# A change to a kernel

A Trainium2 kernel in raw Bass. Each change is traced through the code before it is run; then its result is given, and at the end why.

## The inputs

From the reference program:

~~~python
D_MODEL = 1024
BATCH = 1
SEQ = 1024
DEPTH = 1
GRID_W = 64
CTX_LEN = 256
MLSTM_HEADS = 4
MLSTM_DH = 128
MLSTM_W = MLSTM_HEADS * MLSTM_DH
MLSTM_CHUNK = 64
QK_CONV = 3
N_GATES = 4 * MLSTM_HEADS
ATTN_HEADS = 8
KV_HEADS = 2
ATTN_DH = 64
ATTN_W = ATTN_HEADS * ATTN_DH
KV_W = KV_HEADS * ATTN_DH
GQA_GROUP = ATTN_HEADS // KV_HEADS
WINDOW = 128
ATTN_BLOCK = 128
ROPE_BASE = 10000.0
ROPE_AXIS_PAIRS = ATTN_DH // 4
MIX_W = MLSTM_W + ATTN_W
IN_SPLITS = (2 * MLSTM_W, 3 * MLSTM_W, 4 * MLSTM_W, 4 * MLSTM_W + N_GATES,
             4 * MLSTM_W + N_GATES + ATTN_W, 4 * MLSTM_W + N_GATES + ATTN_W + KV_W)
IN_COLS = 4 * MLSTM_W + N_GATES + ATTN_W + 2 * KV_W
D_FF = 2816
FFN_CONV = 3
EPS = 1e-6
POOL_WINDOWS = (2, 4, 8, 16)
POOL_GROUP = D_MODEL // 8
POOL_WIDTH = len(POOL_WINDOWS) * POOL_GROUP
DIL_PAIRS = ((128, 1), (512, 4), (2048, 16))
DIL_HEADS_PER_GROUP = 4
DIL_HEADS = len(DIL_PAIRS) * DIL_HEADS_PER_GROUP
DIL_HEAD_DIM = 64
REL_BUCKETS = 32
def setup_inputs(seed=0):
    out = dict(first_inputs(seed))
    for name, value in second_inputs(seed + 1).items():
        if name != "x":
            out[name + "_2"] = value
    return out
def setup_inputs(seed=0):
    import zlib
    import numpy as np
    out = dict(_drawn_inputs(seed))
    spreads = {}
    factors = {'ctx': 2.746,
     'norm_mix': 8.0,
     'norm_ffn': 7.132,
     'qk_conv_b': 64.0,
     'mlstm_norm': 8.0,
     'attn_sink': 8.0,
     'ffn_conv_b': 8.0,
     'attn_norm_g_2': 4.157,
     'pool_scale_2': 6.547,
     's5_a_re_2': 64.0,
     's5_a_im_2': 28.352,
     's5_log_dt_2': 30.144,
     's5_b_re_2': 40.448,
     's5_b_im_2': 39.688,
     's5_c_re_2': 40.776,
     's5_c_im_2': 39.776,
     'ffn_norm_g_2': 13.094,
     'final_norm_g_2': 8.019,
     'rel_bias_2': 3.092}
    for name, (base, spread) in spreads.items():
        noise = np.random.default_rng([zlib.crc32(name.encode()), seed]).standard_normal(out[name].shape)
        drawn = base * np.exp(spread * noise) if base else spread * noise
        out[name] = jnp.asarray(drawn.astype(out[name].dtype))
    for name, factor in factors.items():
        out[name] = (out[name] * factor).astype(out[name].dtype)
    return out
~~~

## The kernel

This version passes the check below. Parts that the changes do not touch are left out, as marked.

~~~python
from contextlib import ExitStack
import numpy as np
import concourse.bass as bass
from concourse import mybir
F32 = mybir.dt.float32
F32R = mybir.dt.float32r
ALU = mybir.AluOpType
ACT = mybir.ActivationFunctionType
AX = mybir.AxisListType
P = 128
D = 1024
DK = D // P
# ... lines 13 to 17 left out
BANK = 512
# ... lines 19 to 34 left out
        self.sem, self.base = sem, 0
class Chain:
    def __init__(self, sem):
        self.sem, self.eng, self.base, self.n = sem, None, 0, 0
# ... lines 39 to 69 left out
    def sem(self, name):
        sem = self.nc.alloc_semaphore(name=name)
        if not self.lasting:
            self.stage_sems.append(sem)
        return sem
# ... lines 75 to 176 left out
def load_all(c, name, pairs):
    nc = c.nc
    loaded = c.sem(name)
    with nc.Block() as block:
        @block.sync
        def _(sp):
            with nc.allow_non_contiguous_dma("small vectors, one element to a partition"):
                for dst, src in pairs:
                    sp.dma_start(dst, src).then_inc(loaded, 16)
            sp.wait_ge(loaded, 16 * len(pairs))
def col(ap):
    return ap.rearrange("(k p) -> p k", p=P)
def build(nc, io):
    with ExitStack() as ctx:
# ... lines 191 to 205 left out
        with ExitStack() as s1:
# ... lines 207 to 214 left out
            gates = TileStream(c, "ms", mlstm_jobs(io), h_hi, h_lo, 0, bufs)
            qk_saved = nc.dram_tensor("qk_saved", (P, 2 * MH, TA), F32, kind="Internal").ap()
            ahead = attention(c, io, h_hi, h_lo, xT, ident, mix_saved, qk_saved, bufs, gates)
            assert at == HID_AT
            with ExitStack() as s2:
                mixT = mlstm(c, io, gates, ahead, late, xT, ident, mix_saved, qk_saved, ada, x_saved, s2)
# ... lines 221 to 550 left out
class TileStream:
    def __init__(self, c, name, jobs, hi, lo, bank, bufs, per=3):
# ... lines 553 to 556 left out
        self.loaded = [c.sem(f"{name}_loaded{s}") for s in range(3)]
# ... lines 558 to 586 left out
    def tile_of(self, slot):
        q, j = divmod(slot, self.per)
# ... lines 589 to 592 left out
    def sp(self, sp, begun_ahead=False):
        def load(n):
            i, kh = divmod(n, 2)
            for at, view in self.jobs[i][0]:
                cols = view.shape[2]
                sp.dma_start(self.raw[:, n % 3, :].rearrange("p (k n) -> p k n", k=4)[:, :, at:at + cols],
                             view[:, 4 * kh:4 * kh + 4, :]).then_inc(self.loaded[n % 3], 16)
# ... lines 600 to 609 left out
        for slot in range(self.slots):
            n = self.tile_of(slot)
# ... lines 612 to 614 left out
    def pool(self, pool, begun_ahead=False):
        nc = self.c.nc
        def make(n):
            i, kh = divmod(n, 2)
            pool.wait_ge(self.loaded[n % 3], self.loads_to[n + 1][n % 3])
# ... lines 620 to 630 left out
        for slot in range(self.slots):
            n = self.tile_of(slot)
# ... lines 633 to 635 left out
    def pe(self, pe):
        nc, ps = self.c.nc, self.c.ps
        for slot in range(self.slots):
            q, j = divmod(slot, self.per)
# ... lines 640 to 664 left out
    def empty(self, eng, mine, slot):
        q, j = divmod(slot, self.per)
# ... lines 667 to 676 left out
    def dve(self, dve):
        for slot in range(self.slots):
            self.empty(self.c.nc.vector, True, slot)
            yield
    def act(self, act):
        for slot in range(self.slots):
            self.empty(self.c.nc.scalar, False, slot)
# ... lines 684 to 696 left out
def attention(c, io, h_hi, h_lo, scratch, ident, mix_saved, qk_saved, bufs, gates):
    nc = c.nc
    w_in = io["w_in"][0].rearrange("(k p) n -> p k n", p=P)
    with ExitStack() as tmp:
# ... lines 701 to 719 left out
        sc_ready, band_read, ctx_read, max_ready, exp_ready, t_ready, t_dve, t_c0, t_act, pv_ready, rb_ready, rb_back, y_out, gated, gate_stored = (
            c.sem("at_" + n) for n in ("scores", "band_read", "ctx_read", "max", "exp", "t", "t_dve", "t_c0", "t_act", "pv", "rb", "rb_back",
# ... lines 722 to 774 left out
        after = lambda n, chunks, slot: st_.per * (st_.first[job_of[n] + 1] + chunks) + slot
# ... lines 776 to 1000 left out
        def stream_dve(dve):
            step = c.dve.on(dve)
            for slot, _ in enumerate(st_.dve(dve)):
                if slot in conv_at:
                    x, j = conv_at[slot]
# ... lines 1006 to 1017 left out
        def stream_act(act):
            for slot, _ in enumerate(st_.act(act)):
                if slot in gate_at:
                    for m in (2 * gate_at[slot], 2 * gate_at[slot] + 1):
# ... lines 1022 to 1024 left out
        def stream_sp(sp):
# ... lines 1026 to 1030 left out
            for slot, _ in enumerate(st_.sp(sp)):
                if slot in saved_at:
                    save(saved_at[slot])
                if slot in stored_at:
                    store_gates(sp, stored_at[slot])
                if slot == dup_at:
# ... lines 1037 to 1042 left out
        with nc.Block() as block:
            @block.sync
            def _(sp):
                woven_by(first, stream_sp(sp), side_sp(sp))
                sp.wait_ge(raw_cleared, 1)
                feed.append(gates.sp(sp, begun_ahead=True))
# ... lines 1049 to 1053 left out
            def _(pool):
# ... lines 1055 to 1062 left out
                make.append(gates.pool(pool, begun_ahead=True))
# ... lines 1064 to 1076 left out
def mlstm(c, io, st, ahead, late, xT, ident, mix_saved, qk_saved, ada, x_saved, s2):
# ... lines 1078 to 1089 left out
    with ExitStack() as tmp:
# ... lines 1091 to 1134 left out
        for slot in range(st.slots):
            order += [0] + [1] * (slot >= 10)
# ... lines 1137 to 1215 left out
        def gates_act(act):
# ... lines 1217 to 1222 left out
            for slot in range(24):
                if SILU_AT <= slot < SILU_AT + 2 * MH:
                    silu(slot - SILU_AT, act)
# ... lines 1226 to 1327 left out
def product_norm(c, name, w, k_tiles, src, x, gate, first, bufs, h, gain, shift=None, outer=None, save=None, other=None, ahead=None, in_place=False, kept=None, lead=None, follow=None):
# ... lines 1329 to 1333 left out
    part = lambda half: slice(half * BANK, (half + 1) * BANK)
# ... lines 1335 to 1340 left out
    loaded = [c.sem(f"{name}_loaded{s}") for s in range(2)]
    saved = [c.sem(f"{name}_saved{s}") for s in range(3 if in_place else 2)]
    first_loaded, hi_made, lo_made, used, summed, taken, squared, added, mean_ready, mean_read, r_ready, scaled, rounded = (
        c.sem(f"{name}_{n}") for n in ("first", "hi", "lo", "used", "summed", "taken", "squared", "added", "mean", "mean_read",
# ... lines 1345 to 1358 left out
    def split_hi(act, u):
# ... lines 1360 to 1362 left out
        act.wait_ge(loaded[u % 2], 16 * loads * (u // 2 + 1))
# ... lines 1364 to 1372 left out
    def sync(sp):
# ... lines 1374 to 1376 left out
        for u in range(2 * K):
# ... lines 1378 to 1383 left out
            if kept is not None:
                sp.dma_start(src[:, u % K, part(u // K)], kept[:, u % K, part(u // K)]).then_inc(loaded[u % 2], 16)
            sp.dma_start(raw[:, u % 2, :], w[:, u % K, :]).then_inc(loaded[u % 2], 16)
# ... lines 1387 to 1405 left out
    def scalar(act):
        step = c.act.on(act)
        nc.scalar.preload_act_table_set("natural_log_exp_and_others")
        def square(half):
            act.wait_ge(summed, half + 1)
# ... lines 1411 to 1457 left out
    def vector(dve):
# ... lines 1459 to 1463 left out
        def take(half):
            dve.wait_ge(summed, half + 1)
# ... lines 1466 to 1566 left out
    def tensor(pe):
        def products(u, banks, done):
# ... lines 1569 to 1580 left out
            if done:
# ... lines 1582 to 1588 left out
        pe.nop().then_inc(summed, 1)
# ... lines 1590 to 1604 left out
        pe.nop().then_inc(summed, 1)
# ... lines 1606 to 1626 left out
def seven_down(c, name, w, x, gate, first, h, gain, outer, save, ahead, kept, lead):
    nc = c.nc
    KH, R, S, H, DONE = FK // 2, 5, 4, DK // 2, 2
    N = 7 * KH
    LEFT, RIGHT = slice(0, BANK), slice(BANK, T)
    part = lambda half: RIGHT if half else LEFT
# ... lines 1633 to 1651 left out
    loaded = [c.sem(f"{name}_loaded{s}") for s in range(S)]
# ... lines 1653 to 1659 left out
    def has_loaded(eng, u):
        eng.wait_ge(loaded[u % S], sum(32 if v < 4 * KH else 16 for v in range(u % S, u + 1, S)))
# ... lines 1662 to 1679 left out
    def sync(sp):
        for u in range(N):
# ... lines 1682 to 1685 left out
            sp.dma_start(cell(RAW + u % S), kept[:, k, SLOT[q], :]).then_inc(loaded[u % S], 16)
            if q < 4:
                dst, row, at = BLOCKS[q]
                sp.dma_start(cell(dst(k)), wv[:, row + k, at:at + BANK]).then_inc(loaded[u % S], 16)
# ... lines 1690 to 2043 left out
        if which in (1, 2):
# ... lines 2045 to 2049 left out
        for which in range(4):
# ... lines 2051 to 2245 left out
def mlstm_chunks(c, late, qkT, v, negC, carry, keyw, floor, decay, sel, mgain, ident, saved):
# ... lines 2247 to 2258 left out
    with ExitStack() as tmp:
# ... lines 2260 to 2269 left out
        part = c.sb("ml_part", [P, MH, P], tmp)
# ... lines 2271 to 2274 left out
        (a_ready, e_ready, s_ready, w_ready, bc_ready, qs_ready, vw_ready, c_ready, st_ready, o_ready, o_taken, h_ready,
         part_ready, part_used, sq_ready, rs_ready, hn_ready, t_ready, y_ready) = (
            c.sem("ml_" + n) for n in ("arg", "exp", "score", "w", "bc", "qs", "vw", "cst", "st", "out", "out_taken", "h",
# ... lines 2278 to 2302 left out
        with nc.Block() as block:
# ... lines 2304 to 2424 left out
            def _(dve):
# ... lines 2426 to 2453 left out
                def divide(u):
# ... lines 2455 to 2463 left out
                    if done_at[b] == u:
# ... lines 2465 to 2467 left out
                        dst, done = part[:, :, :], part_ready
                    else:
                        dst, done = hsum[:, b], h_ready
                    step(nc.vector.tensor_tensor(dst, O[:, :, 0:P], r.unsqueeze(2).to_broadcast([P, MH, P]), ALU.mult))
                    dve.nop().then_inc(done, 1)
                    dve.nop().then_inc(o_taken, 1)
                def scale(n):
                    b = closing[n]
                    dve.wait_ge(rs_ready, n + 1)
                    nc.vector.tensor_tensor(hsum[:, b], hsum[:, b], ss[:, b, :].unsqueeze(2).to_broadcast([P, MH, P]), ALU.mult).then_inc(hn_ready, 1)
                def store(n):
                    b = closing[n]
                    if n == 0:
                        dve.wait_ge(mix_loaded, 16)
                    dve.wait_ge(t_ready, n + 1)
                    for h in range(MH):
                        dst = mixT[:, h, b * P:(b + 1) * P]
                        last = nc.vector.scalar_tensor_tensor(dst, heads(3)[:, h, :], mgain[:, h:h + 1], dst, ALU.mult, ALU.mult)
                    last.then_inc(y_ready, 1)
                for u in range(N):
                    if u + 1 < N:
                        prepare(u + 1)
                    state(u)
                    divide(u)
                    for n, b in enumerate(closing):
                        if done_at[b] == u - 1:
                            scale(n)
                        if done_at[b] == u - 2:
                            store(n)
                tail = [n for n, b in enumerate(closing) if done_at[b] >= N - 2]
                scale(tail[1])
                store(tail[0])
                store(tail[1])
    return mixT
POOLS = (2, 4, 8, 16)
DIL, DH, DE = (1, 4, 16), 4, 64
SB_E = 128
SB_TILE = 26
N_BRANCH = 4
O_POOL, O_DIL, O_SB, O_S5 = 0, 512, 2816, 4352
# ... lines 2508 to 2514 stand in the diff
S5_GROUPS = 2 * QT
S5_L = 8
S5_N = T // S5_L
def second_block(c, io, xT, ident, ones, gains, s5, hid, h, saved, proj, branch_gates, bias_parts, pool_kept, kept):
    with ExitStack() as s1:
        c.sb("xn_room", [P, 2 * DK * T], s1)
        yT = c.sb("yT", [P, Y_TILES, T], s1)
        rooms = S5Rooms(c, "s5")
        heads = c.nc.alloc_sbuf_tensor_at("heads01", [P, 4, T], F32, offset=HEADS_AT)
        raw = c.nc.alloc_sbuf_tensor_at("mg_raw", [P, 2, BANK], F32, offset=MERGE_AT["raw"])
        dilated(c, io, proj, bias_parts, pool_kept, s5, rooms, heads, yT, xT, ident)
        c.end_stage()
        stick_branch(c, io, proj, heads, raw, rooms, yT, xT, ident, ones)
        c.end_stage()
        merged, lead = merge(c, io, raw, branch_gates, yT, xT)
    second_feed_forward(c, io, xT, ident, gains, hid, h, saved, kept, merged, lead)
def second_feed_forward(c, io, xT, ident, gains, hid, h, saved, kept, merged, lead):
    x2, down = hid[:, FK - DK:FK, :], []
    up2 = seven_products(c, io, "up2", io["w_up_2"][0], h, x2, None, (c.x_at, Z_AT), kept, None, down)
    out2, _, _ = product_norm(c, "out2", io["w_out_2"][0], DK, xT, x2, None, (x2, saved[1]),
                              product_buffers(c, "out2", (HID_AT, HID_AT + 8 * D, H_AT + 8 * DK * T)), h, lambda k: gains[:, 4, k:k + 1],
                              save=(x2, saved[2]), in_place=True, lead=lead, follow=up2)
    down2, _, _, _, _ = seven_down(c, "down2", io["w_down_2"][0], xT, None, (xT, saved[2]), None,
                             lambda k: gains[:, 5, k:k + 1], None, None, None, kept, up2.lead)
    down.append(down2)
    in_one_block(c.nc, (merged, out2, up2, down2, turn_out(c, io, xT, ident, down2)))
def turn_out(c, io, xT, ident, down):
    nc = c.nc
    SLOTS, EARLY = 4, NB // 2
    rows = nc.alloc_sbuf_tensor_at("out_rows", [P, SLOTS, D], F32, offset=H_AT)
    turned, dve_copied, act_copied = c.sem("out_turned"), c.sem("out_dve"), c.sem("out_act")
    stored = [c.sem(f"out_stored{s}") for s in range(SLOTS)]
    bank = lambda b, half: c.ps[:, 4 + 2 * (b % 2) + half, :]
    def free(eng, b):
        if b >= SLOTS:
# ... lines 2550 to 2591 left out
def projection_pairs(io, proj, gates, u_dram):
# ... lines 2593 to 2601 left out
    tiles += [(w_in[:, :, O_S5 + m * P:O_S5 + (m + 1) * P], "steps", u_dram[8 * m:8 * m + 8].rearrange("g ch s k -> (g ch) s k")) for m in range(4)]
    for b in range(N_BRANCH):
        wg = io["w_gate_2"][0, b].rearrange("(k p) n -> p k n", p=P)
        tiles += [(wg[:, :, m * P:(m + 1) * P], "sigmoid", gates[:, b * DK + m, :]) for m in range(DK)]
    return [tiles[i:i + 2] for i in range(0, len(tiles), 2)]
class Projections:
# ... lines 2608 to 2655 left out
    def distance_bias(self, io, skewed):
# ... lines 2657 to 2659 left out
        self.b_zeroed, self.b_loaded, self.b_summed, self.off_ready, self.skew_stored = (
            self.c.sem("bias_" + n) for n in ("zeroed", "loaded", "summed", "off", "stored"))
# ... lines 2662 to 2703 left out
    def sp(self, sp):
        def load(t, part):
            sp.dma_start(self.raw[:, self.unit(t, part)], self.pairs[t][part][0]).then_inc(self.raw_loaded[self.unit(t, part)], 16)
        def store(t):
            for part, (_, kind, dst) in enumerate(self.pairs[t]):
# ... lines 2709 to 2712 left out
                if kind == "steps":
# ... lines 2714 to 2774 left out
    def scalar(self, act, left_saved):
# ... lines 2776 to 2788 left out
        def post(t, part):
# ... lines 2790 to 2798 left out
            else:
                if self.pairs[t - 1][0][1] == "steps":
# ... lines 2801 to 2844 left out
    def vector(self, dve, x_scale):
# ... lines 2846 to 2885 left out
        def rest(t, i):
            e, slot = self.entry(t, i)
            dve.wait_ge(self.hi_made, e + 1)
            dve.wait_ge(self.s_made, 4 * t + i - 1)
            tt(self.w_lo[:, slot, :], self.source(t, i), self.w_hi[:, slot, :].bitcast(F32), ALU.subtract).then_inc(self.lo_dve, 1)
# ... lines 2891 to 2893 left out
        for which in range(1, 4):
# ... lines 2895 to 3018 left out
def load_bias(sp, tile, skewed, g, loaded):
    for m in range(DH):
        head = 2 * (m % 2) + m // 2
        at = (g * DH + head) * P * SKEW
        for part in range(2):
            sp.dma_start(tile[:, part, m, :], bass.AP(skewed.tensor, at + 127 + P * (1 - part), [[SKEW - 1, P], [1, P]])).then_inc(loaded, 16)
# ... lines 3025 to 3041 left out
def dilated(c, io, proj, bias_parts, pool_kept, s5, rooms, heads, yT, spare, ident):
# ... lines 3043 to 3071 left out
    scored, scores_read, max_made, exp_made, turned, t_dve, t_act, pv, o_made, row_made, done = (
        c.sem("dil_" + n) for n in ("scores", "scores_read", "max", "exp", "t", "t_dve", "t_act", "pv", "o", "row", "done"))
# ... lines 3074 to 3081 left out
    core = S5Core(c, io, s5, rooms, yT, (3, 7, 11, 15), (9, 13, 17, 21), GLU_AT, v_loaded[1], (o_made, v_taken))
# ... lines 3083 to 3105 left out
    sub_ready, e_ready, y_ready, y_turned = (c.sem("dily_" + n) for n in ("sub", "exp", "y", "turned"))
# ... lines 3107 to 3165 left out
    def side_dve(dve):
# ... lines 3167 to 3200 left out
        def log_sums(n):
# ... lines 3202 to 3206 left out
            dve.nop().then_inc(done, 1)
# ... lines 3208 to 3281 left out
    def side_sp(sp):
# ... lines 3283 to 3301 left out
        sp.wait_ge(done, 1)
# ... lines 3303 to 3310 left out
        sp.wait_ge(done, 2)
# ... lines 3312 to 3340 left out
                next(own, None)
            for _ in own:
                pass
        @block.scalar
        def _(act):
            own, side = core.act(act), side_act(act)
            for step in range(N_DIL + N_MIX):
                take_values(act, 1, step)
                next(side)
                next(own, None)
            for _ in own:
                pass
def stick_branch(c, io, proj, heads, raw, rooms, yT, spare, ident, ones):
    nc = c.nc
    H = 4
    q_of = lambda h: (spare[:, 4 + h % 2, :] if h // 2 else heads[:, h % 2, :])
    k_of = lambda h: (spare[:, 6 + h % 2, :] if h // 2 else heads[:, 2 + h % 2, :])
    v = spare[:, 0:4, :].rearrange("p m (b e) -> p (m b) e", e=512)
    tri_loaded, heads_loaded, ahead_loaded = (c.sem("sb_" + n) for n in ("tri", "heads23", "ahead"))
    put = lambda n, shape, kind, at: nc.alloc_sbuf_tensor_at("sb_" + n, shape, kind, offset=at)
    t, d = (put(n, [P, 4, BANK], F32, at) for n, at in (("t", 175296), ("d", 183488)))
    s_hi, s_lo = (put(n, [P, 4, BANK], F32R, at) for n, at in (("s_hi", 191680), ("s_lo", 217024)))
    tri = put("tri", [P, 2, P], F32, 225216)
    later, upto, zeros = (put(n, [P, P], F32R, 226240 + 4 * P * x) for x, n in enumerate(("later", "upto", "zeros")))
    units = []
    for hp in range(H // 2):
        for half in (1, 0):
            kbs = list(range(4 * half + 3, -1, -1))
            for n, kb in enumerate(kbs):
                units += [(2 * hp + x, half, kb, max(0, kb * P - half * BANK), n, len(kbs)) for x in range(2)]
    N = len(units)
    ended, e = [], 0
    for h, half, kb, q0, n, total in units:
        e += n == total - 1
        ended.append(e)
    z_ready, l_ready, sp_ready, hi_ready, lo_ready, sum_ready, arg_ready, r_ready, w_ready, pv_ready, y_ready, made, d_ready = (
        c.sem("sb_" + n + "_done") for n in ("z", "l", "sp", "hi", "lo", "sum", "arg", "r", "w", "pv", "y", "made", "d"))
    glu = io["s5_w_glu_2"][0].rearrange("(k p) n -> p k n", p=P)
    glu_loaded, glu_gates, glu_exp, glu_summed, glu_done = (
# ... lines 3380 to 3386 stand in the diff
        return [i for i in range(len(glu_jobs)) if glu_issued(u - 2) < 8 * i + ready <= glu_issued(u - 1)]
    def own(u):
        return units[u][2] >= 4 * units[u][1]
    if True:
        def side_pe(pe):
            def glu_products_upto(first, last):
                for i, part, k in glu_products[first:last]:
                    t, n = glu_jobs[i]
                    if k == 0 and part:
                        if i:
                            pe.wait_ge(glu_exp, i)
                        if t >= 2 and n == 0 and GLU_LOADS[t]:
                            pe.wait_ge(glu_loaded, 32 * GLU_LOADS[t])
                    if k == 0 and part == 0 and i:
                        pe.wait_ge(glu_done, i)
                    ins = nc.tensor.matmul(c.ps[:, part, :], rooms.cs[:, t % 2, part, k, :], rooms.y_rows[:, k, n * BANK:(n + 1) * BANK],
                                           start=(k == 0), stop=(k == 3))
                    if k == 3:
                        ins.then_inc(glu_gates if part else glu_summed, 1)
            def logits(u):
                h, half, kb, q0, n, _ = units[u]
                if u >= 2:
                    pe.wait_ge(d_ready, u - 1)
                if u == N // 2:
                    pe.wait_ge(heads_loaded, 16)
                last = nc.tensor.matmul(c.ps[:, 2 + u % 2, q0:BANK], k_of(h)[:, kb * P:(kb + 1) * P],
                                        q_of(h)[:, half * BANK + q0:(half + 1) * BANK], start=True, stop=not own(u), skip_group_check=True)
                if own(u):
                    last = nc.tensor.matmul(c.ps[:, 2 + u % 2, q0:q0 + P], ident[:, :], tri[:, 1, :], start=False, stop=True,
                                            skip_group_check=True)
                last.then_inc(z_ready, 1)
            def sums(u):
                q0, n = units[u][3], units[u][4]
                R = c.ps[:, 4 + u % 2, :]
                if n == 0:
                    if u >= 2:
                        pe.wait_ge(arg_ready, u - 1)
                    nc.tensor.matmul(R.rearrange("p (b t) -> p b t", b=4), upto[:, :], zeros[:, :].unsqueeze(1).to_broadcast([P, 4, P]), start=True, stop=False, skip_group_check=True)
                pe.wait_ge(hi_ready, u + 1)
                nc.tensor.matmul(R[:, q0:BANK], later[:, :], s_hi[:, u % 4, q0:BANK], start=False, stop=False, skip_group_check=True)
            def sums_end(u):
                q0 = units[u][3]
                R = c.ps[:, 4 + u % 2, :]
                pe.wait_ge(lo_ready, u + 1)
                nc.tensor.matmul(R[:, q0:BANK], later[:, :], s_lo[:, u % 4, q0:BANK], start=False, stop=True,
                                 skip_group_check=True).then_inc(sum_ready, 1)
            def rest_of_block(u):
                q0, n, total = units[u][3:6]
                R = c.ps[:, 4 + u % 2, :]
                pe.wait_ge(arg_ready, u + 1)
                if n == total - 1:
# ... lines 3438 to 3450 left out
            glu_products_upto(0, GLU_LEAD)
# ... lines 3452 to 3469 left out
        def side_act(act):
# ... lines 3471 to 3490 left out
            def glu_gate(i):
                act.wait_ge(glu_gates, i + 1)
                if i >= 2:
                    act.wait_ge(glu_done, i - 1)
                nc.scalar.activation(rooms.room[:, i % 2, 0:BANK], c.ps[:, 1, :], ACT.Exp, scale=-1.0).then_inc(glu_exp, 1)
# ... lines 3496 to 3524 left out
        def side_dve(dve):
# ... lines 3526 to 3537 left out
                    dve.wait_ge(pv_ready, u - 3)
                dve.wait_ge(sp_ready, u + 1)
                nc.vector.tensor_tensor(d[:, u % 4, q0:BANK], c.ps[:, 2 + u % 2, q0:BANK], t[:, u % 4, q0:BANK],
                                        ALU.subtract).then_inc(d_ready, 1)
            def args(u):
                q0 = units[u][3]
                dve.wait_ge(d_ready, u + 1)
                dve.wait_ge(sum_ready, u + 1)
                nc.vector.tensor_tensor(d[:, u % 4, q0:BANK], d[:, u % 4, q0:BANK], c.ps[:, 4 + u % 2, q0:BANK],
                                        ALU.subtract).then_inc(arg_ready, 1)
            def glu_sigmoid(i):
                e = rooms.room[:, i % 2, 0:BANK]
                dve.wait_ge(glu_exp, i + 1)
                step(nc.vector.tensor_scalar(e, e, 1.0, 8.0e37, ALU.add, ALU.min))
                step(nc.vector.reciprocal(e, e))
            def glu_multiply(i):
                t, n = glu_jobs[i]
                dve.wait_ge(glu_summed, i + 1)
                nc.vector.tensor_tensor(yT[:, Y_S5 + t, :].rearrange("p (k s) -> p s k", s=S5_L)[:, 4 * n:4 * n + 4, :],
                                        c.ps[:, 0, :].rearrange("p (s k) -> p s k", k=S5_N),
                                        rooms.room[:, i % 2, 0:BANK].rearrange("p (s k) -> p s k", k=S5_N), ALU.mult).then_inc(glu_done, 1)
            soft(0)
            soft(1)
            yield
            for u in range(N + 3):
                if u < N:
                    args(u)
                if u + 2 < N:
                    soft(u + 2)
                for i in glu_at(u, 8):
                    glu_multiply(i)
                for i in glu_at(u - 1, 4):
                    glu_sigmoid(i)
                yield
        def side_sp(sp):
# ... lines 3573 to 3582 stand in the diff
        def _(sp):
            side_sp(sp)
        @block.gpsimd
        def _(pool):
            for _ in side_pool(pool):
                pass
        @block.tensor
        def _(pe):
            for _ in side_pe(pe):
                pass
        @block.vector
        def _(dve):
            for _ in side_dve(dve):
                pass
        @block.scalar
        def _(act):
            for _ in side_act(act):
                pass
class S5Tables:
    def __init__(self, c, io, ident, s5, wide, ctx):
        self.c, self.io, self.ident, self.s5 = c, io, ident, s5
        POW = S5_L + 1
        small = c.sb("s5_small", [P, 11, QT], ctx)
        self.small = [c.vec[:, 2, j * QT:(j + 1) * QT] for j in range(3)] + [small[:, j, :] for j in range(11)]
        self.bt, self.bb, self.ct = (c.sb("s5_" + n, [P, 2, QT, SC], ctx) for n in ("b", "bb", "ct"))
        self.cc = c.sb("s5_c", [P, 2, 4, P], ctx)
        self.ramp = c.sb("s5_ramp", [P, 32], ctx)
        self.dsk = c.sb("s5_d", [SC, S5_GROUPS], ctx)
        self.skip = c.sb("s5_skip", [SC, 4, SC], ctx)
        self.half_pi = c.sb("half_pi", [P, 1], ctx)
        self.powp, self.powl, self.pre, self.pim = (c.sb("s5_" + n, [P, QT, POW], ctx) for n in ("powp", "powl", "pre", "pim"))
        self.coarse, self.fine, self.rnd = (c.sb("s5_" + n, [P, QT, 32], ctx) for n in ("coarse", "fine", "rnd"))
        self.bm = wide[:, 0:4, :].rearrange("p m t -> p (m t)").rearrange("p (j q x) -> p j q x", j=2, q=QT)
        self.cp = c.sb("s5_cp", [P, 2, QT, POW, SC], ctx)
        self.bpre = c.sb("s5_bpre", [P, 2, QT, S5_L, SC], ctx)
        self.kern = self.bpre[0:SC].rearrange("p j q s ch -> p (j q) (s ch)")
        self.cs = wide[:, 4:8, :].rearrange("p m t -> p (m t)").rearrange("p (j q x) -> p j q x", j=2, q=QT)
        self.tmp4 = self.bm.rearrange("p j q x -> p (j q x)")[:, 2 * QT * P - QT * POW * SC:].rearrange("p (q d ch) -> p q d ch", q=QT, d=POW)
        self.tmpb = self.cs[:, 1].rearrange("p q (s ch) -> p q s ch", s=S5_L)
        self.loaded, self.ramp_loaded, self.stored = (c.sem("s5_" + n) for n in ("loaded", "ramp_loaded", "stored"))
        (self.a_ready, self.v_ready, self.pw_arg, self.pw_ready, self.ph_ready, self.cs_ready, self.c_turned, self.c_taken,
         self.b_ready, self.bbar_ready, self.b_turned, self.b_taken, self.cp_ready, self.k_summed, self.k_taken) = (
            c.sem("s5_" + n) for n in ("prep_act", "prep_dve", "pw_arg", "pw", "phase", "cs", "c_turned", "c_taken", "b", "bbar",
                                       "b_turned", "b_taken", "cp", "k_sum", "k_taken"))
    def load(self, eng):
        io, nc = self.io, self.c.nc
        with nc.allow_non_contiguous_dma("runs of one state"):
            eng.dma_start(self.ramp[:, :], io["k_ramp"]).then_inc(self.ramp_loaded, 16)
            eng.dma_start(self.dsk[:, :], io["s5_d_2"][0].rearrange("(g ch) -> ch g", ch=SC)).then_inc(self.ramp_loaded, 16)
            for gg in range(2):
                rows = slice(64 * gg, 64 * gg + 64)
                for j, name in enumerate(("s5_b_re_2", "s5_b_im_2")):
                    eng.dma_start(self.bt[rows, j, :, :], io[name][0].rearrange("(q g) s ch -> g s q ch", g=2)[gg]).then_inc(self.loaded, 16)
                for j, name in enumerate(("s5_c_re_2", "s5_c_im_2")):
                    eng.dma_start(self.cc[:, j, :, 64 * gg:64 * gg + 64], io[name][0].rearrange("(y g) ch s -> (g ch) y s", y=4)).then_inc(self.loaded, 16)
    def act(self, act):
# ... lines 3639 to 3672 left out
        cs = self.cs
        act.wait_ge(self.b_ready, 2)
        step(nc.scalar.activation(cs[:, 1], cs[:, 0], ACT.Sin, scale=SAFE))
        step(nc.scalar.activation(cs[:, 0], cs[:, 0], ACT.Abs))
        step(nc.scalar.activation(cs[:, 0], cs[:, 0], ACT.Sin, scale=-TWO_PI, bias=self.half_pi[:, 0:1]))
        act.dma_start(self.s5["cs"], cs).then_inc(self.stored, 16)
# ... lines 3679 to 3699 left out
    def dve(self, dve):
# ... lines 3701 to 3707 left out
        bt, bb, ct, cp, tmp4, cs = self.bt, self.bb, self.ct, self.cp, self.tmp4, self.cs
# ... lines 3709 to 3758 left out
        dve.wait_ge(self.loaded, 128)
# ... lines 3760 to 3780 left out
        by = lambda p: p[:, :, :].unsqueeze(3).to_broadcast(shape)
# ... lines 3782 to 3794 left out
        ph = cs[:, 0].rearrange("p q (a b) -> p q a b", a=4)
        tt(ph, coarse[:, :, 0:4].unsqueeze(3).to_broadcast([P, QT, 4, 32]), fine[:, :, :].unsqueeze(2).to_broadcast([P, QT, 4, 32]), ALU.add)
        flat = cs[:, 0].rearrange("p q k -> p (q k)")
# ... lines 3798 to 3818 left out
    def pe(self, pe):
        c, nc = self.c, self.c.nc
        pe.wait_ge(self.loaded, 128)
# ... lines 3822 to 3835 left out
                last = nc.tensor.transpose(c.ps[:, 6 + n % 2, i * P:(i + 1) * P],
                                           self.bpre[:, j, 4 * (n % 4) + i].rearrange("p s ch -> p (s ch)"), self.ident[:, :])
            last.then_inc(self.b_turned, 1)
            if n % 2:
                yield
        pe.wait_ge(self.cp_ready, 1)
        pe.wait_ge(self.b_taken, 8)
        for n in range(8):
            if n >= 2:
                pe.wait_ge(self.k_taken, n - 1)
            rows = slice(64 * (n % 2), 64 * (n % 2) + 64)
            for i in range(4):
                q = 4 * (n // 2) + i
                dst = c.ps[0:SC, 6 + n % 2, i * P:(i + 1) * P]
                for j in range(2):
                    last = nc.tensor.matmul(dst, self.bb[rows, j, q, :], self.cp[rows, j, q, 0:S5_L, :].rearrange("p d ch -> p (d ch)"),
                                            start=(j == 0), stop=(j == 1))
            last.then_inc(self.k_summed, 1)
            if n % 2:
                yield
def s5_scratch(c):
    dram = lambda name, shape: c.nc.dram_tensor(name, shape, F32, kind="Internal").ap()
    return {"bm": dram("s5_bm_scratch", (P, 2, QT, P)), "cp": dram("s5_cp_scratch", (P, 2, QT, S5_L + 1, SC)),
            "cs": dram("s5_cs_scratch", (P, 2, QT, S5_N)), "kern": dram("s5_kern_scratch", (SC, S5_GROUPS, P)),
            "u": dram("s5_u_scratch", (S5_GROUPS, SC, S5_L, S5_N)), "y": dram("s5_y_scratch", (4, P, S5_L, S5_N)),
            "decay": c.vec[:, 2, 112:112 + QT]}
class S5Core:
    def __init__(self, c, io, s5, rooms, yT, at_in, at_out, at_glu, after, ends):
        self.c, self.s5, self.rooms, self.yT = c, s5, rooms, yT
        self.at_in, self.at_out, self.at_glu, self.after, self.ends = at_in, at_out, at_glu, after, ends
        self.glu = io["s5_w_glu_2"][0].rearrange("(k p) n -> p k n", p=P)
        work = yT[:, Y_S5:Y_S5 + 4, :].rearrange("p m t -> p (m t)").rearrange("p (j x) -> p j x", x=BANK)
        self.x, self.gs, self.yy = work[:, 0:4, :], work[:, 4:6, :], work[:, 6, :]
        (self.v_summed, self.x_made, self.x_ready, self.g_ready, self.s_ready, self.summed, self.out, self.y_back, self.glu_summed, self.glu_gated,
         self.glu_done, self.zeroed) = (c.sem("s5_" + n) for n in ("v_sum", "x_made", "x_ready", "g", "state_ready", "sum", "out", "y_back", "glu_sum",
# ... lines 3871 to 3877 stand in the diff
        POW = S5_L + 1
        def inputs(m):
            pe.wait_ge(self.in_loaded[m], 16 * (S5_L + 2))
            if m >= 2:
                pe.wait_ge(self.out, m - 1)
            elif m:
                pe.wait_ge(self.x_made, 4)
            for j in range(2):
                for q in range(4):
                    for gg in range(2):
                        last = nc.tensor.matmul(c.ps[64 * gg:64 * gg + 64, j, q * P:(q + 1) * P],
                                                r.bm[:, j, q, 64 * gg:64 * gg + 64], r.chunk[:, 8 * m + 2 * q + gg, :], start=True, stop=True)
            last.then_inc(self.v_summed, 1)
        def outputs(m):
            pe.wait_ge(self.out_loaded[m], 16 * (S5_L + 1))
            pe.wait_ge(self.s_ready, m + 1)
            pe.wait_ge(self.x_made, 4 * min(m + 2, 4))
            if m == 3:
                pe.wait_ge(self.out, 3)
            for q in range(4):
                pair = [(2 * q + gg, slice(64 * gg, 64 * gg + 64), c.ps[:, gg, q * P:(q + 1) * P]) for gg in range(2)]
                for g, rows, dst in pair:
                    nc.tensor.matmul(dst, r.toep[:, g, :], r.chunk[:, 8 * m + g, :], start=True, stop=False)
                for j in range(2):
                    for g, rows, dst in pair:
                        last = nc.tensor.matmul(dst[:, 1:P], r.cp[rows, j, q, 1:POW, :].rearrange("p d ch -> p (d ch)"),
                                                r.state[rows, j, q, 0:S5_N - 1], start=False, stop=(j == 1))
            last.then_inc(self.summed, 1)
        def gate_rows(i, piece):
            t, n = divmod(i, 2)
            if piece == 0:
                if i == 0:
                    pe.wait_ge(self.y_back, 16 * 4)
                    pe.wait_ge(self.out, 4)
                elif i == 1:
                    pe.wait_ge(self.ends[0], 3 * NB)
                    pe.wait_ge(self.ends[1], 20)
                else:
                    pe.wait_ge(self.glu_done, i - 1)
                pe.wait_ge(self.glu_loaded[t % 2], 32 * (t // 2 + 1))
            for part, k in [(part, k) for part in range(2) for k in range(4)][4 * piece:4 * piece + 4]:
                last = nc.tensor.matmul(c.ps[:, self.glu_banks[i][part], :], r.cs[:, t % 2, part, k, :], r.y_rows[:, k, n * BANK:(n + 1) * BANK], start=(k == 0), stop=(k == 3))
            if piece == 1:
                last.then_inc(self.glu_summed, 1)
        for step in range(self.steps):
            for m in range(4):
                if step == self.at_in[m]:
                    inputs(m)
                if step == self.at_out[m]:
                    outputs(m)
            for i, at in enumerate(self.at_glu):
# ... lines 3929 to 3931 left out
    def dve(self, dve):
        nc, c, x, gs, decay = self.c.nc, self.c, self.x, self.gs, self.s5["decay"]
        tt = nc.vector.tensor_tensor
        def turn(m):
            cos, sin = (self.rooms.cs[:, m % 2, j].rearrange("p q k -> p (q k)") for j in range(2))
# ... lines 3937 to 3954 left out
        def multiply(i):
            t, n = divmod(i, 2)
            dve.wait_ge(self.glu_gated, i + 1)
            tt(self.yT[:, Y_S5 + t, :].rearrange("p (k s) -> p s k", s=S5_L)[:, 4 * n:4 * n + 4, :], c.ps[:, self.glu_banks[i][0], :].rearrange("p (s k) -> p s k", k=S5_N),
               self.rooms.room[:, i % 2, 0:BANK].rearrange("p (s k) -> p s k", k=S5_N), ALU.mult).then_inc(self.glu_done, 1)
        for step in range(self.steps):
# ... lines 3961 to 3965 left out
            for i, at in enumerate(self.at_glu):
# ... lines 3967 to 3969 left out
    def act(self, act):
        nc, c, chunk, y_dram = self.c.nc, self.c, self.rooms.chunk, self.s5["y"]
        def gelu(m):
            act.wait_ge(self.summed, m + 1)
            nc.scalar.activation(chunk[:, 8 * m:8 * m + 8, :].rearrange("p (i g) k -> p g i k", g=2),
                                 c.ps[:, 0:2, :].rearrange("p b (i k) -> p b i k", k=S5_N), ACT.Gelu_apprx_tanh).then_inc(self.out, 1)
        def sigmoid(i):
            act.wait_ge(self.glu_summed, i + 1)
            if i >= 2:
                act.wait_ge(self.glu_done, i - 1)
            nc.scalar.activation(self.rooms.room[:, i % 2, 0:BANK], c.ps[:, self.glu_banks[i][1], :], ACT.Sigmoid).then_inc(self.glu_gated, 1)
        for step in range(self.steps):
            for m in range(4):
                if step == self.at_out[m] + 1:
                    gelu(m)
            for i, at in enumerate(self.at_glu):
# ... lines 3986 to 3988 left out
    def pool(self, pool):
        nc, c, gs, yy, state, y_dram = self.c.nc, self.c, self.gs, self.yy, self.rooms.state, self.s5["y"]
        step_of = c.pool.on(pool)
        tt = lambda out, a, b, op: step_of(nc.gpsimd.tensor_tensor(out, a, b, op))
        def make_state(m):
            cos, sin = (self.rooms.cs[:, m % 2, j].rearrange("p q k -> p (q k)") for j in range(2))
            s_re, s_im = (state[:, j].rearrange("p q k -> p (q k)") for j in range(2))
            pool.wait_ge(self.g_ready, m + 1)
            if m:
                pool.wait_ge(self.summed, m)
# ... lines 3999 to 4005 left out
        def store(m):
            pool.wait_ge(self.out, m + 1)
            for s in range(S5_L):
                pool.dma_start(y_dram[m].rearrange("(g ch) s k -> s ch g k", ch=SC)[s],
                               self.rooms.chunk[s * SC:(s + 1) * SC, 8 * m:8 * m + 8, :]).then_inc(self.y_stored[m], 16)
        def back(m):
            pool.wait_ge(self.y_stored[m], 16 * S5_L)
            pool.dma_start(self.rooms.y_rows[:, m, :], y_dram[m].rearrange("p s k -> p (s k)")).then_inc(self.y_back, 16)
        def load_glu(t):
            if t >= 2:
                pool.wait_ge(self.glu_summed, 2 * t - 2)
            for part in range(2):
                pool.dma_start(self.rooms.cs[:, t % 2, part], self.glu[:, :, t * P + part * BANK:(t + 1) * P + part * BANK]).then_inc(self.glu_loaded[t % 2], 16)
        def load_chunk(m):
            for s in range(S5_L):
                pool.dma_start(self.rooms.chunk[s * SC:(s + 1) * SC, 8 * m:8 * m + 8, :],
                               self.s5["u"].rearrange("g ch s k -> s ch g k")[s, :, 8 * m:8 * m + 8, :]).then_inc(self.in_loaded[m], 16)
        nc.gpsimd.memset(self.rooms.toep, 0.0).then_inc(self.zeroed, 1)
        pool.wait_ge(self.after, 16)
        load_chunk(0)
        load_inputs(pool, self.s5, self.rooms, 0, self.in_loaded[0])
        pool.wait_ge(self.zeroed, 1)
        load_outputs(pool, self.s5, self.rooms, 0, self.out_loaded[0])
        load_chunk(1)
        pool.wait_ge(self.v_summed, 1)
        load_inputs(pool, self.s5, self.rooms, 1, self.in_loaded[1])
        for m in range(4):
            make_state(m)
            if m < 2:
                load_chunk(m + 2)
                pool.wait_ge(self.v_summed, m + 2)
                load_inputs(pool, self.s5, self.rooms, m + 2, self.in_loaded[m + 2])
            if m < 3:
                pool.wait_ge(self.summed, m + 1)
                load_outputs(pool, self.s5, self.rooms, m + 1, self.out_loaded[m + 1])
            store(m)
            if m:
                back(m - 1)
# ... lines 4044 to 4051 stand in the diff
HEADS_AT = 200640
class S5Rooms:
    def __init__(self, c, name):
        put = lambda n, shape, at: c.nc.alloc_sbuf_tensor_at(f"{name}_{n}", shape, F32, offset=MERGE_AT[at])
        self.room = put("room", [P, 2, 8 * P], "room")
        self.toep = self.room[:, 0, :].rearrange("p (g x) -> p g x", g=8)
        self.state = self.room[:, 1, :].rearrange("p (j q x) -> p j q x", j=2, q=4)
        self.bm = put("bm", [P, 2, 4, P], "bm")
        self.cs = put("cs", [P, 2, 2, 4, S5_N], "cs")
        self.cp = put("cp", [P, 2, 4, S5_L + 1, SC], "cp")
        self.chunk = put("chunk", [P, S5_GROUPS, S5_N], "chunk")
        self.y_rows = put("y_rows", [P, 4, T], "chunk")
def load_inputs(sp, s5, rooms, m, loaded):
    qs = slice(4 * m, 4 * m + 4)
    sp.dma_start(rooms.bm[:, :, :, :], s5["bm"][:, :, qs, :]).then_inc(loaded, 16)
    sp.dma_start(rooms.cs[:, m % 2], s5["cs"][:, :, qs, :]).then_inc(loaded, 16)
def load_outputs(sp, s5, rooms, m, loaded):
    sp.dma_start(rooms.cp[:, :, :, :, :], s5["cp"][:, :, 4 * m:4 * m + 4, :, :]).then_inc(loaded, 16)
    for s in range(S5_L):
        sp.dma_start(rooms.toep[s * SC:(s + 1) * SC, :, s * SC:P], s5["kern"][:, 8 * m:8 * m + 8, 0:P - s * SC]).then_inc(loaded, 16)
def branch_rows(io, tile, h):
    return io["w_branch_2"][0][tile * P:(tile + 1) * P, h * BANK:(h + 1) * BANK]
def merge(c, io, raw, gates, yT, spare):
    nc = c.nc
    M = DK // 2
    ORDER = (0, 2, 1, 3)
    GROUPS, UNITS = 2 * N_BRANCH, 8 * 2 * N_BRANCH
    put = lambda n, shape, kind, at: nc.alloc_sbuf_tensor_at(f"mg_{n}", shape, kind, offset=MERGE_AT[at])
    second_raw = put("second_raw", [P, 2, BANK], F32, "w1_hi")
    gate = put("gates", [P, 4, BANK], F32, "gates")
    w_hi, w_lo, s_hi, s_lo = ([put(f"{n}{i}", [P, M, BANK], F32R, f"{n[0]}{i}_{n[2:]}") for i in range(2)] for n in ("w_hi", "w_lo", "s_hi", "s_lo"))
    y_tile = [sum(BRANCH_TILES[:b]) for b in range(N_BRANCH)]
    def unit(u):
        g, n, m = u // 8, u // 4 % 2, u % 4
        return g, ORDER[g // 2], g % 2, n, m
# ... lines 4087 to 4106 left out
    loaded, gate_loaded = [c.sem(f"mg_loaded{s}") for s in range(2)], [c.sem(f"mg_gate{s}") for s in range(4)]
    hi_made, lo_made, summed, taken, added = (c.sem("mg_" + n) for n in ("hi", "lo", "summed", "taken", "added"))
# ... lines 4109 to 4120 left out
    def sync(sp):
        todo = list(enumerate(weights))[2:]
        def load_weight():
# ... lines 4124 to 4127 left out
            sp.dma_start(raw_of(i), branch_rows(io, y_tile[b] + k, h)).then_inc(second_loaded if i < 4 else loaded[i % 2], 16)
        for _ in range(2):
            load_weight()
        for u in range(UNITS):
# ... lines 4132 to 4134 left out
            sp.dma_start(gate[:, u % 4, :], gates[:, b * DK + h * M + m, n * BANK:(n + 1) * BANK]).then_inc(gate_loaded[u % 4], 16)
            while u >= 3 and todo and step_of["w", *weights[todo[0][0] - 2]] <= max(0, u - 3):
                load_weight()
    def slot_free(eng, job):
        if job[0] == "w":
            if job[1] >= 2:
                eng.wait_ge(summed, 8 * (job[1] - 1))
            elif job[1] == 1:
                eng.wait_ge(lo_made, number["w", 0, M - 1] + 1)
        elif job[1]:
            eng.wait_ge(summed, 16 * job[1] - 4 + 4 * job[2])
    def scalar(act):
        def split_hi(i):
# ... lines 4148 to 4150 left out
            if job[0] == "w":
                w = weights.index(job[1:])
                if w >= 4:
                    act.wait_ge(loaded[w % 2], 16 * (w // 2 - 1))
# ... lines 4155 to 4160 left out
    def vector(dve):
# ... lines 4162 to 4166 left out
        def take(u):
            dve.wait_ge(summed, u + 1)
# ... lines 4169 to 4185 left out
    def tensor(pe):
        for u in range(UNITS):
# ... lines 4188 to 4198 left out
            last.then_inc(summed, 1)
    def lead_load(sp, u):
        if u == 0:
            sp.wait_ge(summed, UNITS - 4)
    def lead_split(act, u):
        if u == 0:
            act.wait_ge(summed, UNITS - 4)
# ... lines 4206 to 4297 left out
~~~

## The check

Each version is built for the chip and then run in the instruction-level simulator with its race detector on. The run must end, and the outputs must be finite and agree with the reference within bounds. A version can fail by a data race, a semaphore race, a deadlock, NaN or inf, wrong values, a read of memory that it has not written, or a refusal by the build. The simulator fills memory that was never written with NaN and refuses most reads of bytes that still belong to an earlier tile.

## Change 1, to the kernel above

~~~diff
--- before.py
+++ after.py
@@ -2508,7 +2508,7 @@
 Y_POOL, Y_DIL, Y_SB, Y_S5, Y_TILES = 0, 4, 6, 10, 14
 BRANCH_TILES = (4, 2, 4, 4)
 SKEW = 384
-GLU_AT = (25, 27, 29, 31)
+GLU_AT = ()
 ROUND = 1.5 * 2.0 ** 23
 QT = 16
 SC = 16
@@ -3380,7 +3380,7 @@
         c.sem("sb_glu_" + n) for n in ("loaded", "gates", "exp", "summed", "done"))
     glu_jobs = [divmod(i, 2) for i in range(len(GLU_AT), 8)]
     glu_products = [(i, part, k) for i in range(len(glu_jobs)) for part in (1, 0) for k in range(4)]
-    GLU_LEAD, GLU_LOADS = 4, (0, 0, 0, 1)
+    GLU_LEAD, GLU_LOADS = 4, (0, 0, 1, 2)
     def glu_issued(u):
         return 0 if u < -1 else min(len(glu_products), GLU_LEAD + (u + 1) * (len(glu_products) - GLU_LEAD) // (N - 4))
     def glu_at(u, ready):
@@ -3573,10 +3573,12 @@
             for j in range(2):
                 sp.dma_start(tri[:, j, :], io["k_stick"][:, 2 * j, :]).then_inc(tri_loaded, 16)
             sp.dma_start(spare[:, 4:8, :], proj[:, SB_TILE + 4:SB_TILE + 8, :]).then_inc(heads_loaded, 16)
-            for part in range(2):
-                sp.dma_start(rooms.cs[:, 1, part], glu[:, :, 3 * P + part * BANK:4 * P + part * BANK]).then_inc(glu_loaded, 16)
             for k in range(2):
                 sp.dma_start(raw[:, k, :], branch_rows(io, k, 0)).then_inc(ahead_loaded, 16)
+            for t in (2, 3):
+                sp.wait_ge(glu_summed, 2 * t - 2)
+                for part in range(2):
+                    sp.dma_start(rooms.cs[:, t % 2, part], glu[:, :, t * P + part * BANK:(t + 1) * P + part * BANK]).then_inc(glu_loaded, 16)
             sp.wait_ge(ahead_loaded, 32)
     with nc.Block() as block:
         @block.sync
@@ -3871,7 +3873,7 @@
                                                                    "glu_gated", "glu_done", "zeroed"))
         self.in_loaded, self.out_loaded, self.y_stored = ([c.sem(f"s5_{n}{m}") for m in range(4)] for n in ("in", "mats", "stored"))
         self.glu_loaded = [c.sem(f"s5_glu_loaded{s}") for s in range(2)]
-        self.steps = at_glu[-1] + 5
+        self.steps = at_out[-1] + 3
         self.glu_banks = [(0, 1)] + [((7, 2), (0, 1))[i % 2] for i in range(7)]
     def pe(self, pe):
         nc, c, r = self.c.nc, self.c, self.rooms
@@ -4044,8 +4046,9 @@
         load_glu(0)
         load_glu(1)
         back(3)
-        load_glu(2)
-        pool.wait_ge(self.glu_loaded[0], 64)
+        for slot in range(2):
+            pool.wait_ge(self.glu_loaded[slot], 32)
+        pool.wait_ge(self.y_back, 16 * 4)
 MERGE_AT = {"room": 52416, "bm": 60608, "cs": 64704, "raw": 72896, "chunk": 76992, "gates": 93376, "s0_hi": 101568, "s0_lo": 109760,
             "w1_hi": 175296, "w1_lo": 183488, "s1_hi": 191680, "s1_lo": 199872, "w0_hi": 208064, "w0_lo": 216256, "cp": 109888}
 DIL_AT = {"o1": 93376, "lg": 101696, "stat": 116416, "others": 175296, "o": 191936, "tokens": 217024, "bias": 221120}
~~~

### Trace

1. The diff, hunk by hunk.
   - `GLU_AT = ()`: S5Core runs no GLU job; `glu_jobs` grows from 4 to 8.
   - `GLU_LOADS` becomes (0, 0, 1, 2): thresholds of `glu_loaded` in `side_pe`.
   - `side_sp`: one load pair (t=3) becomes two pairs (t=2 and t=3) into `rooms.cs[:, t % 2]`, behind waits on `glu_summed`, after the two `raw` loads. All four DMAs increment the single semaphore `glu_loaded`.
   - `self.steps = at_out[-1] + 3`.
   - Pool tail: `load_glu(2)` and its wait go; waits for both `glu_loaded[slot]` at 32 and for `y_back` at 64 come.

2. Step count of the core. `at_out` is (9, 13, 17, 21), so steps = 24, trips 0 to 23. PE issues `outputs(3)` at 21; ACT issues `gelu(3)` at `at_out[m] + 1` = 22. Both lie inside. The loops over `self.at_glu` are empty, so `glu_banks[i]` is never indexed, and `at_glu[-1]` on an empty tuple no longer occurs. The conditions of the DVE loop are left out (lines 3961 to 3965); nothing printed puts a core job past 23.

3. Pool tail. Did `gate_rows(0)` carry a wait that is now lost? It held `wait_ge(self.y_back, 64)` and `wait_ge(self.out, 4)`. The pool now waits 64 on `y_back`, and `store(3)` already waited `out` at 4 before `back(3)`. Each slot of the core's `glu_loaded` gets exactly two DMAs, total 32, so the wait at 32 covers everything. `rooms.cs` for t=0 and 1 and `y_rows` have landed before the pool leaves the block. This closes.

4. Memory taken over by the stick stage. `cs` occupies 64704 to 72896, `raw` 72896 to 76992, `chunk`/`y_rows` 76992 to 93376. `s_hi` ends at 199872, below the heads at 200640, which end at 217024 where `s_lo` starts. `rooms.room` was `toep` and `state`; their readers are core jobs of the previous stage. `yT` at Y_S5, used by the core as `x`, `gs`, `yy`, is likewise finished work there. Rows t=0 and 1 are now written by `glu_multiply(0..3)` before the merge stage. No overlap appears.

5. Pace in the stick stage. Units: 2 head pairs x (8 + 4) key blocks x 2 = 48, so N = 48. There are 64 products and `glu_issued(u) = min(64, 4 + (u + 1) * 60 // 44)`. Values: u=-1 gives 4, u=2 gives 8, u=43 gives 64. On DVE, can `glu_multiply(i)` come before `glu_sigmoid(i)`? For i=0: sigmoid needs `glu_at(u - 1, 4)`: issued(-2)=0 < 4 <= issued(-1)=4, so u - 1 = 0 and u = 1. Multiply: issued(1)=6 < 8 <= issued(2)=8, so u = 3. A step issues at most 2 products and two steps at most 3, so crossing 8i+4 and then 8i+8 takes at least two steps, and the sigmoid stays earlier. Last, i=7: 64 is reached at 43, multiply at u=44, inside N + 3 = 51. All eight are done.

6. PSUM banks 0 and 1. `pe.wait_ge(glu_exp, i)` stands before bank 1 is rewritten and `pe.wait_ge(glu_done, i)` before bank 0 is. Job i reuses `room[:, i % 2]` behind ACT's wait `glu_done >= i - 1`. These hold for eight jobs as for four. Is there a cycle? Part 0 of job i is at least three steps after the products of job i-1, whose multiply stands one DVE step later. The printed order shows no cycle; the exact PE and ACT trip bodies are left out (3452 to 3469, 3496 to 3524).

7. Overwrite of weights. For t=2 SP waits `glu_summed >= 2`: jobs 0 and 1, the readers of slot 0, are complete, since part 1 comes first and part 0's last matmul increments; matmuls complete in program order by the Trainium skill's TensorE page. For t=3 SP waits 4: jobs 2 and 3, readers of slot 1, are complete. The buffer bytes are safe from early overwriting.

8. The count in `glu_loaded`. Is each threshold met only by the loads it names? SP issues:
   - after `glu_summed >= 2`: t=2 part 0, +16; t=2 part 1, +16;
   - after `glu_summed >= 4`: t=3 part 0, +16; t=3 part 1, +16.
   Nothing between them waits for the t=2 pair to land. PE at job 4 (t=2, n=0, part 1, k=0) does `wait_ge(glu_loaded, 32)`; at job 6 it waits 64.

9. Does `glu_summed >= 4` imply that the t=2 pair landed? That value comes from job 3's last matmul. Jobs 2 and 3 have t=1 with GLU_LOADS[1] = 0, and the guard needs `t >= 2`, so none of them waits on `glu_loaded`. The first PE wait on that semaphore is job 4's, after the fourth increment. So SP may issue the t=3 pair while t=2 is in flight and while PE stands at 32.

10. Consequence with numbers. The Trainium skill's DMA page says that each of up to 16 engines posts its own +1, that completion is not FIFO per issuing engine, and that two DMAs in flight on one semaphore can let an intermediate wait pass early. Suppose the t=2 parts have given 16 + 12 and t=3 part 0 gives 4: the sum is 32, PE passes, and slot 0 is incomplete. The usual spacing of two jobs (about 12 units) makes that unlikely in time but supplies no ordering edge. The wait at 64 is the total and is sound.

11. Could something outside `glu_loaded` order the pair? `ahead_loaded` is waited on only after all four DMAs, and counts only the `raw` loads. The old code had one pair and one wait at its full total, so no intermediate threshold existed. The core's `glu_loaded` was split by slot. The suspicion stands.

12. Weighing. Step count, tail waits, banks, room reuse and pace close on printed lines. The remaining fault is the wait `glu_loaded >= 32`, which increments of the t=3 loads can also meet because nothing orders them after the t=2 completion. It exists on every schedule as a missing edge, and the resulting read of slot 0 would be its secondary effect. The forecast is a semaphore race reported at that wait.

Verdict before the run: it fails with a semaphore race (chance of passing: 12 in 100).

### Result

The version failed with a semaphore race.

~~~text
SemaphoreRace: PE (I-24790) waits for semaphore $133 sb_glu_loaded >= 32, which can be met by SP (I-24241) (incremented it to 16), SP (I-24242) (incremented it to 32) and also by SP (I-24244) (incremented it to 48), SP (I-24245) (incremented it to 64): on hardware the wait may pass after either.
~~~

## Trying a fix

Steps 8 to 10 found this fault: PE's wait for 32 on sb_glu_loaded should count I-24241 and I-24242, the t=2 pair, but I-24244 and I-24245, the t=3 pair, can also meet it. The t=3 loads must be issued only after the t=2 pair has landed.

~~~diff
--- before.py
+++ after.py
@@ -3580,4 +3580,5 @@
                 for part in range(2):
                     sp.dma_start(rooms.cs[:, t % 2, part], glu[:, :, t * P + part * BANK:(t + 1) * P + part * BANK]).then_inc(glu_loaded, 16)
+                sp.wait_ge(glu_loaded, 32 * (t - 1))
             sp.wait_ge(ahead_loaded, 32)
     with nc.Block() as block:
~~~

SP now waits for 32, the full total of the t=2 pair, before it issues the t=3 pair, so the later increments are ordered after the ones PE counts. The new wait for 64 is also a full total. Both depend only on SP's own issued loads, so they add no cycle, and no memory is added. What remains is a second fault in left-out lines, such as the weaving of the shortened core, which this race may have hidden. Chance of passing: 87 in 100.

The patched version passed the check.

The run confirms the wait for 32 in SP's loop as a cure in the simulator; the patched version was not run on a chip. It gives up the overlap of the t=2 and t=3 loads. The same line's second wait, for 64, holds SP until the t=3 pair has landed, which this race does not need. All of change 1 is kept. A semaphore for each slot, as the core's `glu_loaded` has, would also separate the two pairs.

## Why change 1 failed

An increment that a wait did not count is safe when it is ordered after the wait, or after the increments that the wait counted. The rule is the race detector's; the Trainium skill's DMA page gives the ground, engines that finish independently. On a chip an early pass could feed PE unlanded slot 0 weights. The earlier kernel had one pair on `glu_loaded` and one wait at 32, its total.

The trace in hindsight. The forecast before the first run was right, by the real cause. Steps 8 and 9 decided it and hold: no wait for landing separates the pairs, and `glu_summed >= 4` comes from jobs that skip `glu_loaded`. Step 11 rightly found the old single pair safe. Recounted: N = 48, 64 products, sigmoid 0 at u = 1, multiply 0 at u = 3, multiply 7 at u = 44, 24 core steps. Steps 2 and 6 leaned partly on left-out trip bodies. The pass of the patched version, which keeps steps, tail waits and pace, settles those doubts for the simulator.

To carry over. When a second group of DMAs is added to a semaphore that already has a wait, check that the first group's wait is still that semaphore's full total, or that the later DMAs are issued only after the first group has landed or after something which waited for it. An ordering wait that protects the buffer being overwritten does not show that earlier loads landed, unless what signals it waited for them.
